# A change to a kernel

A Trainium2 kernel in raw Bass. Each change is traced through the code before it is run; then its result is given, and at the end why.

## The inputs

From the reference program:

~~~python
D_MODEL = 1024
BATCH = 1
SEQ = 256
DEPTH = 2
DEC_BATCH = 1
DEC_SEQ = 512
PAST_LEN = 128
F32 = jnp.float32
NORM_EPS = 1e-6
HEAD_DIM = 64
ROT_DIM = HEAD_DIM // 4
ROPE_THETA = 500000.0
A_PATTERNS = ((128, 1), (512, 4), (2048, 16))
A_GROUPS = len(A_PATTERNS)
A_HEADS = 6
A_WIDTH = A_HEADS * HEAD_DIM
A_QKV = A_GROUPS * A_WIDTH
B_HEADS = 4
B_HEAD_DIM = 128
B_WIDTH = B_HEADS * B_HEAD_DIM
B_CONV = 3
B_CHUNK = 64
C_HEADS = 4
C_QK_DIM = HEAD_DIM
C_V_DIM = 2 * C_QK_DIM
C_QK_WIDTH = C_HEADS * 2 * C_QK_DIM
C_WIDTH = C_HEADS * C_V_DIM
C_QBLK = 128
N_BRANCH = 3
BRANCH_WIDTH = A_WIDTH + B_WIDTH + C_WIDTH
D_FF = -(-8 * D_MODEL // (3 * 256)) * 256
IN_SPLITS = (A_QKV, A_QKV, A_QKV, B_WIDTH, B_WIDTH, B_WIDTH, 4 * B_HEADS,
             C_QK_WIDTH, C_QK_WIDTH, C_WIDTH, N_BRANCH * D_MODEL)
IN_COLS = sum(IN_SPLITS)
IN_OFFSETS = tuple(int(v) for v in np.cumsum(IN_SPLITS)[:-1])
kernel_name = "hybrid_dilated_mlstm_diffattn_encoder"
def setup_inputs(seed: int = 0) -> dict:
    key = jax.random.key(seed)
    ks = jax.random.split(key, 24)
    def nrm(k, shape, scale):
        return jax.random.normal(k, shape, F32) * scale
    def gain(k, shape):
        return 1.0 + 0.05 * jax.random.normal(k, shape, F32)
    forget_mask = jnp.array([0.0, 1.0, 0.0, 1.0], F32)[None, :, None]
    forget_init = jnp.linspace(3.0, 6.0, B_HEADS, dtype=F32)[None, None, :]
    return {
        "x_prompt": nrm(ks[0], (BATCH, SEQ, D_MODEL), 1.0),
        "x_sample": nrm(ks[1], (DEC_BATCH, DEC_SEQ, D_MODEL), 1.0),
        "norm1_g": gain(ks[2], (DEPTH, D_MODEL)),
        "w_in": nrm(ks[3], (DEPTH, D_MODEL, IN_COLS), D_MODEL ** -0.5),
        "a_qn_g": gain(ks[4], (DEPTH, HEAD_DIM)),
        "a_kn_g": gain(ks[5], (DEPTH, HEAD_DIM)),
        "b_conv_w": nrm(ks[6], (DEPTH, B_CONV, B_WIDTH), B_CONV ** -0.5),
        "b_conv_b": nrm(ks[7], (DEPTH, B_WIDTH), 0.02),
        "b_wq": nrm(ks[8], (DEPTH, B_HEADS, B_HEAD_DIM, B_HEAD_DIM), B_HEAD_DIM ** -0.5),
        "b_wk": nrm(ks[9], (DEPTH, B_HEADS, B_HEAD_DIM, B_HEAD_DIM), B_HEAD_DIM ** -0.5),
        "b_gate_bias": nrm(ks[10], (DEPTH, 4, B_HEADS), 0.1) + forget_mask * forget_init,
        "b_hn_g": gain(ks[11], (DEPTH, B_WIDTH)),
        "c_qn_g": gain(ks[12], (DEPTH, C_QK_DIM)),
        "c_kn_g": gain(ks[13], (DEPTH, C_QK_DIM)),
        "c_lambda": nrm(ks[14], (DEPTH, 4, C_QK_DIM), 0.1),
        "c_hn_g": gain(ks[15], (DEPTH, C_V_DIM)),
        "w_branch": nrm(ks[16], (DEPTH, BRANCH_WIDTH, D_MODEL), B_WIDTH ** -0.5),
        "w_out": nrm(ks[17], (DEPTH, D_MODEL, D_MODEL), D_MODEL ** -0.5),
        "norm2_g": gain(ks[18], (DEPTH, D_MODEL)),
        "w_ffn_in": nrm(ks[19], (DEPTH, D_MODEL, 2 * D_FF), D_MODEL ** -0.5),
        "w_ffn_out": nrm(ks[20], (DEPTH, D_FF, D_MODEL), D_FF ** -0.5),
    }
def setup_inputs(seed=0):
    import zlib
    import numpy as np
    out = dict(_drawn_inputs(seed))
    spreads = {}
    factors = {'a_qn_g': 8.0, 'a_kn_g': 8.0}
    for name, (base, spread) in spreads.items():
        noise = np.random.default_rng([zlib.crc32(name.encode()), seed]).standard_normal(out[name].shape)
        drawn = base * np.exp(spread * noise) if base else spread * noise
        out[name] = jnp.asarray(drawn.astype(out[name].dtype))
    for name, factor in factors.items():
        out[name] = (out[name] * factor).astype(out[name].dtype)
    return out
~~~

## The kernel

This version passes the check below. Parts that the changes do not touch are left out, as marked.

~~~python
from contextlib import ExitStack
import concourse.bass as bass
from concourse import mybir
import numpy as np
F32 = mybir.dt.float32
F32R = mybir.dt.float32r
ALU = mybir.AluOpType
ACT = mybir.ActivationFunctionType
AX_X = mybir.AxisListType.X
P = 128
D = 1024
KD = D // P
DEPTH = 2
SEQS = ((0, 2), (2, 4))
NT = 6
TOK = NT * P
HALF_TOK = TOK // 2
EPS = 1e-6
HD = 64
ROT = 8
A_H = 6
A_G = 3
A_W = A_H * HD
# ... lines 24 to 30 left out
GROUPS = FF_TILES // 2
# ... lines 32 to 39 left out
OUT_PART = A_W + 2 * A_H
# ... lines 41 to 60 left out
CHUNKS = chunk_list()
# ... lines 62 to 65 left out
def chunk_of(s):
    kind = s[0]
# ... lines 68 to 75 left out
    if kind == "branch":
        b, j = s[1], s[2] // 2
        return (C_BRANCH + j // 2, j % 2) if b == 0 else (C_BRANCH + 1 + b, j)
# ... lines 79 to 85 stand in the diff
        for s, (t0, n) in enumerate(SEQS):
            base = len(preps)
            for t in range(n + (g == 0)):
                preps.append((g, s, t if t < n else None, t))
# ... lines 90 to 93 left out
    for u in range(len(units) + 1):
        while loaded < len(preps) and (loaded < 3 or 1 + max(
                i for i, x in enumerate(units) if loaded - 3 in x[3]) <= u):
            order.append((("a_load", loaded), 0))
# ... lines 98 to 107 stand in the diff
def token_rows(g, s, t, halo):
    t0, n = SEQS[s]
# ... lines 110 to 135 left out
def mask_of(g, s, t):
    if g == 0:
        return slice(0, 3, 2) if t == 0 else slice(1, 4, 2) if t == SEQS[s][1] - 1 else slice(1, 3)
    m = {(1, 1): 4, (1, 0): 5, (2, 1): 6, (2, 0): 7}[g, s]
# ... lines 140 to 149 stand in the diff
    return order
C_UNITS = [(s, t, h) for s, (t0, n) in enumerate(SEQS) for t in range(n) for h in range(C_H)]
def c_order():
    order, u0, p0 = [(("c_lambda",), 0)], 0, 0
# ... lines 154 to 169 left out
C_PREPS = [(s, t) for s, (t0, n) in enumerate(SEQS) for t in range(n)]
def side_order():
    order = list(A_ORDER) + [(("a_merge", 0), 5)]
    for t in range(NT):
# ... lines 174 to 188 stand in the diff
def side_needs(s):
    kind = s[0]
    if kind == "a_load":
        return ("piece", 3 * PREPS[s[1]][0] + 3, 1) if PREPS[s[1]][0] < 2 else ("bc", 1)
    if kind == "b_rows":
# ... lines 194 to 201 stand in the diff
             ("first", 4), ("first", 5), ("norm", 1), ("rms", 3), ("first", 6), ("first", 7)]
    for t in range(4):
        steps += [("piece", 0, t), ("norm", t + 2)] + ([("rms", t + 4)] if t < 2 else []) + [("piece", 1, t)]
    steps += [("piece", 0, 4), ("piece", 0, 5), ("piece", 1, 4), ("piece", 1, 5)]
    dense = [("piece", 2, t) for t in range(NT)] + [("piece", c, t) for c in range(3, 9) for t in range(NT)]
# ... lines 207 to 218 stand in the diff
                since = 0
        else:
            assert not blocked, side[0]
            step = dense.pop(0)
# ... lines 223 to 237 left out
STEPS = schedule()
DENSE = [s for s in STEPS if s[0] in ("piece", "bc", "bg", "gate", "branch", "turn", "wout")]
INDEX = {s: n for n, s in enumerate(DENSE)}
DONE_AT = [1 + max(n for s, n in INDEX.items() if chunk_of(s)[0] == c) for c in range(len(CHUNKS))]
STAGED = [s for s in DENSE if s[0] in ("piece", "bc", "bg", "gate", "branch")]
# ... lines 243 to 247 left out
def split_plan():
    plan = {}
    for c in range(2, len(CHUNKS)):
        before = [s for s in DENSE[DONE_AT[c - 2]:] if chunk_of(s)[0] == c - 1]
        before = [s for s in before if INDEX[s] < min(n for x, n in INDEX.items() if chunk_of(x)[0] == c)]
# ... lines 253 to 259 left out
        self.eng, self.sem, self.n, self.base = eng, sem, 0, 0
# ... lines 261 to 265 left out
    def link(self, ins):
        self(ins)
        self.wait()
def build(nc, io):
    ctx = ExitStack()
    with ctx:
        def sb(name, shape, dt=F32):
            return ctx.enter_context(nc.sbuf_tensor(name, shape, dt))
        def sem(name):
            s = ctx.enter_context(nc.semaphore(name))
            sems.append(s)
            return s
        sems = []
        def dram(name, shape):
            return nc.dram_tensor(name, shape, F32, kind="Internal").ap()
# ... lines 281 to 289 left out
        x_save = dram("x_save", (TOK, D))
# ... lines 291 to 294 left out
        ident = sb("ident", [P, P])
# ... lines 296 to 300 left out
        a_gain = sb("a_gain", [P, 2, HD])
# ... lines 302 to 314 left out
        ps = ctx.enter_context(nc.psum_tensor("ps", [P, 8, 512], F32))
# ... lines 316 to 330 left out
        a_p = area("a", A_H * 2 * P)
        a_pt = area("a", A_H * 2 * P)
        a_o = area("a", 2 * OUT_PART).rearrange("p (r n) -> p r n", r=2)
# ... lines 334 to 353 left out
        g_lf = area("bg", 2 * TOK).rearrange("p (d n) -> p d n", d=2)
        g_f = area("bg", 2 * TOK).rearrange("p (d n) -> p d n", d=2)
# ... lines 356 to 362 left out
        c_at = area("c", 4 * P)
        c_o = area("c", C_W)
# ... lines 365 to 370 stand in the diff
        w_hi = sem("w_hi")
        w_lo = sem("w_lo")
# ... lines 373 to 376 left out
        gate_in = [sem(f"gate_in{i}") for i in range(2)]
        part_in = [sem(f"part_in{i}") for i in range(2)]
        act_c, dve_c = sem("act_chain"), sem("dve_chain")
        n_rstd, n_xn, n_tr, n_hi, n_lo = (sem(x) for x in ("n_rstd", "n_xn", "n_tr", "n_hi", "n_lo"))
        x_saved, x_back = sem("x_saved"), sem("x_back")
# ... lines 382 to 387 left out
        a_tr, a_qkt, a_sc, a_mx, a_pr = (sem(x) for x in ("a_tr", "a_qkt", "a_sc", "a_mx", "a_pr"))
        a_ptr, a_pta, a_ptd, a_pv, a_ov = (sem(x) for x in ("a_ptr", "a_pta", "a_ptd", "a_pv", "a_ov"))
# ... lines 390 to 392 left out
        bg_in, bg_abs, bg_ln, bg_scan, bg_col, bg_cols = (
            sem(x) for x in ("bg_in", "bg_abs", "bg_ln", "bg_scan", "bg_col", "bg_cols"))
        b_cin, b_win, b_vin = sem("b_cin"), sem("b_win"), sem("b_vin")
        b_conv, b_exp, b_u_s, b_qk, b_qke, b_bc, b_dg, b_dec, b_sc, b_wt, b_nd, b_h, b_sq, b_ssq, b_rs, b_fin = (
# ... lines 397 to 408 left out
        c_store = sem("c_store")
# ... lines 410 to 414 left out
        for u, (g, s, t, _) in enumerate(UNITS):
# ... lines 416 to 437 left out
        def decay(n, d, j):
            if d == 0:
                at = sum(n - i for i in range(j)) * P
                dm = b_d[:, 0, at:at + (n - j) * P]
                return dm, dm[:, 0:P]
            at = sum(i + 1 for i in range(j)) * P
            dm = b_d[:, 1, at:at + (j + 1) * P]
            return dm, dm[:, j * P:(j + 1) * P]
        def score_bank(nk, h):
# ... lines 447 to 452 stand in the diff
        with nc.Block() as block:
            @block.sync
            def _(sp):
                sp.dma_start(ident[:, :], io["t_ident"]).then_inc(start, 16)
                sp.dma_start(masks[:, :, :], io["t_masks"]).then_inc(start, 16)
                sp.dma_start(rope[:, :, :], io["t_rope"]).then_inc(start, 16)
                xp = io["x_prompt"].rearrange("b (t p) d -> p (b t) d", p=P)
                xs = io["x_sample"].rearrange("b (t p) d -> p (b t) d", p=P)
                sp.dma_start(x[:, 0:2, :], xp).then_inc(start, 16)
                sp.dma_start(x[:, 2:NT, :], xs).then_inc(start, 16)
                sp.wait_ge(start, 80)
            @block.vector
            def _(dve):
                dve.memset(eps[:, :], EPS)
        with nc.Fori(0, DEPTH) as layer:
            with nc.Block() as block:
# ... lines 469 to 479 left out
                def ffn(step_in, step_out, eng, tallies=()):
# ... lines 481 to 483 left out
                    turns = (GROUPS - 3) // 2
                    before = [t.n for t in tallies]
# ... lines 486 to 496 left out
                    step_out(0, GROUPS - 2, out_sub(GROUPS - 2), 1, "before last")
                    step_out(0, GROUPS - 1, out_sub(GROUPS - 2) + 2, 0, "last")
                @block.sync
# ... lines 500 to 508 stand in the diff
                        sp.dma_start(gate_bias[0:4, :], io["b_gate_bias"][layer].rearrange("k h -> h k"),
                                     allow_slow_non_contiguous=True
                                     ).then_inc(const_in, 16)
                        for j in range(3):
                            sp.dma_start(conv_w[:, j, :], io["b_conv_w"][layer, j].rearrange("(h c) -> c h", c=P),
                                         allow_slow_non_contiguous=True
                                         ).then_inc(const_in, 16)
                        sp.dma_start(conv_b[:, :], io["b_conv_b"][layer].rearrange("(h c) -> c h", c=P),
# ... lines 517 to 526 stand in the diff
                                sp.wait_ge(w_lo, n - RAW + 1)
                            sp.dma_start(wraw[:, n % RAW, 0:nk * w].rearrange("p (k n) -> p k n", k=nk),
                                         w_of[src][layer, :, k0:k0 + nk, col:col + w]
                                         ).then_inc(w_in_s[n % RAW], 16)
                    def sp_in(i, a0, base, par, kind):
                        for j in range(4):
                            r = (base + j) % RAW
                            sp.wait_ge(w_lo, 12 * i + (base + j - RAW + 1))
                            sp.dma_start(wraw[:, r, :].rearrange("p (k n) -> p k n", k=KD),
                                         w_gu[layer, j % 2, 2 * (2 * i + a0) + j // 2]).then_inc(w_in_s[r], 16)
                    def sp_out(i, a0, base, par, kind):
                        for j in range(2):
                            r = (base + j) % RAW
                            sp.wait_ge(w_lo, 12 * i + (base + j - RAW + 1))
                            sp.dma_start(wraw[:, r, :], w_dn[layer, 2 * (2 * i + a0) + j]).then_inc(w_in_s[r], 16)
# ... lines 542 to 544 left out
                def _(pool):
# ... lines 546 to 550 left out
                    def store_staged(step):
                        m = STAGE[step]
                        s = m % 2
                        if step[0] == "branch":
                            _, b, d = step
# ... lines 556 to 669 left out
                    def load_c(p):
# ... lines 671 to 673 left out
                        if p == 0:
                            pool.wait_ge(b_store, 16 * len(B_UNITS))
# ... lines 676 to 682 left out
                                       ).then_inc(c_lin, 16)
                        pool.dma_start(c_v[:, t, :], qkv_c[rows, 2, :]).then_inc(c_vin, 16)
# ... lines 685 to 692 stand in the diff
                        src = o_tok[b - 1, t * P:(t + 1) * P, :]
                        pool.dma_start(turn_in[:, t % 2, :], src).then_inc(t_in[t % 2], 16)
                    for step in STEPS:
# ... lines 696 to 741 left out
                        elif kind == "c_norm":
# ... lines 743 to 746 left out
                            pool.dma_start(o_tok[1, r0:r0 + P, :], c_o).then_inc(c_store, 16)
                            if p == SEQS[0][1] - 1:
# ... lines 749 to 764 stand in the diff
                def _(act):
                    chain = Tally(act, act_c)
                    nc.scalar.preload_act_table_set("natural_log_exp_and_others")
                    def split(c, n):
# ... lines 769 to 773 left out
                        act.activation(wh[:, half, j, 0:w], wraw[:, n % RAW, 0:w], ACT.Copy).then_inc(w_hi, 1)
# ... lines 775 to 801 left out
                    def dense(step):
# ... lines 803 to 831 left out
                        elif kind == "turn":
                            _, b, t = step
# ... lines 834 to 838 left out
                    def side_step(step):
                        kind = step[0]
                        if kind == "a_fold":
# ... lines 842 to 846 left out
                            act.activation(a_qk[:, r, :, :].rearrange("p i n -> p (i n)"), side[:, 0:2 * A_W],
                                           ACT.Copy).then_inc(a_qkt, 1)
                        elif kind == "a_score":
                            u = step[1]
                            nk = len(UNITS[u][3])
                            for h in range(A_H):
                                if h % (A_H // 2) == 0:
                                    act.wait_ge(a_mx, 2 * u + 1 + h // (A_H // 2))
                                pr = a_p[:, h * nk * P:(h + 1) * nk * P]
                                ins = act.activation(pr, pr, ACT.Exp, bias=unit_s[:, h:h + 1], scale=HD ** -0.5,
                                                     accum_out=a_o[:, u % 2, A_W + A_H + h:A_W + A_H + h + 1])
                            ins.then_inc(a_pr, 1)
                        elif kind == "a_turn":
# ... lines 860 to 866 stand in the diff
                            act.activation(m_w[:, 0:18], m_w[:, 0:18], ACT.Exp, scale=HD ** -0.5).then_inc(m_exp, 1)
                        elif kind == "b_gates":
                            act.wait_ge(bg_abs, 1)
                            chain.link(act.activation(g_f[0:4, :, :], g_f[0:4, :, :], ACT.Exp, scale=-1.0))
                            act.activation(g_f[0:4, :, :], g_f[0:4, :, :], ACT.Ln, bias=1.0).then_inc(bg_ln, 1)
# ... lines 872 to 1000 left out
                def _(dve):
# ... lines 1002 to 1018 left out
                    def norm(m):
# ... lines 1020 to 1022 left out
                        dve.tensor_tensor(xl[:, :, t * P:(t + 1) * P], blk, xh[:, :, t * P:(t + 1) * P].bitcast(F32),
                                          ALU.subtract).then_inc(n_lo, 1)
                    def normed_heads(step, pair):
                        _, c, t = step
                        i, m = HEADS[step], STAGE[step]
                        w, gain, q_k = (A_W, a_gain, c % 3) if c < 9 else (C_W, c_gain, c - C_C)
                        n = w // HD
                        heads = lambda ap: ap.rearrange("p (h c) -> p h c", c=HD)
                        dst, tab = heads(stage[:, m % 2, 0:w]), rope[:, t if t < SEQS[1][0] else t - SEQS[1][0], :]
# ... lines 1032 to 1038 stand in the diff
                        dve.tensor_tensor(dst, heads(pair[:, 0, 0:w]), head_s[:, 1, 0:n].unsqueeze(2).to_broadcast(
                            [P, n, HD]), ALU.mult).then_inc(h_scaled, 1)
                        dve.wait_ge(h_scaled, i + 1)
                        chain.link(dve.tensor_tensor(dst, dst, gain[:, q_k, :].unsqueeze(1).to_broadcast([P, n, HD]),
# ... lines 1043 to 1056 left out
                    def dense(step):
# ... lines 1058 to 1061 left out
                        elif kind == "branch":
                            _, b, d = step
# ... lines 1064 to 1069 left out
                            ins = dve.tensor_tensor(e2, ps_pair(n)[:, :, 0:HALF_TOK], e2, ALU.mult)
# ... lines 1071 to 1083 left out
                        elif kind == "turn":
                            _, b, t = step
# ... lines 1086 to 1088 left out
                            dve.tensor_tensor(lo[:, 0:k, t * P:(t + 1) * P],
                                              ps_pair(n)[:, 0, 0:k * P].rearrange("p (k n) -> p k n", k=k),
                                              hi[:, 0:k, t * P:(t + 1) * P].bitcast(F32), ALU.subtract
                                              ).then_inc(t_lo, 1)
# ... lines 1093 to 1099 stand in the diff
                    def side_step(step):
                        kind = step[0]
                        if kind == "a_score":
                            u = step[1]
                            g, s, t, pr = UNITS[u]
                            nk = len(pr)
# ... lines 1106 to 1111 left out
                            for h in range(A_H):
                                if h == A_H // 2:
                                    chain.wait()
                                    dve.tensor_scalar(unit_s[:, 0:h], a_o[:, u % 2, A_W:A_W + h], -HD ** -0.5, None,
                                                      ALU.mult).then_inc(a_mx, 1)
# ... lines 1117 to 1122 left out
                            dve.tensor_scalar(unit_s[:, A_H // 2:A_H], a_o[:, u % 2, A_W + A_H // 2:A_W + A_H],
                                              -HD ** -0.5, None, ALU.mult).then_inc(a_mx, 1)
                        elif kind == "a_turn":
# ... lines 1126 to 1136 stand in the diff
                            mi = m_in[:, t % 2, :, :]
                            if t >= 2:
                                dve.wait_ge(d_done, INDEX["turn", 0, t - 2] + 1)
# ... lines 1140 to 1158 left out
                            dve.tensor_tensor(m_o[:, t % 2, :].rearrange("p (h c) -> p h c", h=A_H), m_sc[:, 0],
                                              m_sc[:, 2], ALU.add).then_inc(m_out, 1)
                        elif kind == "b_gates":
                            dve.wait_ge(d_done, INDEX["turn", 0, NT - 1] + 1)
                            chain(dve.memset(g_zero, 0.0))
                            dve.wait_ge(bg_in, 64)
                            for d in range(2):
                                for k, v in enumerate((g_li, g_lf)):
                                    chain(dve.tensor_scalar(v[0:4, d, :], v[0:4, d, :], gate_bias[0:4, 2 * d + k:2 * d + k + 1],
                                                            None, ALU.add))
                            chain.wait()
# ... lines 1170 to 1179 stand in the diff
                                    def rv(ap):
                                        v = ap[0:4, d, sl]
# ... lines 1182 to 1211 left out
                        elif kind == "b_decay":
# ... lines 1213 to 1216 left out
                            for d in range(2):
                                for j in range(n):
                                    bank = side[:, 512 * (2 + d):512 * (2 + d) + 512]
                                    ins = dve.tensor_tensor(decay(n, d, j)[1], bank[:, j * P:(j + 1) * P],
                                                            masks[:, 1 + d, :], ALU.add)
                            ins.then_inc(b_dg, 1)
                        elif kind == "b_score":
# ... lines 1224 to 1228 left out
                            for j in range(n):
                                f, b = decay(n, 0, j)[0], decay(n, 1, j)[0]
                                dve.tensor_tensor(f, side[:, 512 * j + j * P:512 * j + n * P], f, ALU.mult)
                                ins = dve.tensor_tensor(b, side[:, 512 * j:512 * j + (j + 1) * P], b, ALU.mult)
# ... lines 1233 to 1369 left out
                def _(pe):
# ... lines 1371 to 1381 left out
                    def dense(step):
# ... lines 1383 to 1412 left out
                        elif kind == "turn":
# ... lines 1414 to 1418 left out
                            for k in range(MIX_ROWS[b][1]):
                                src = m_o[:, t % 2, k * P:(k + 1) * P] if b == 0 else turn_in[:, t % 2, k * P:(k + 1) * P]
                                mm = pe.transpose(pair[:, 0, k * P:(k + 1) * P], src, ident[:, :])
                            mm.then_inc(d_done, 1)
                    def wide_product(pair, half, j, nk, w_row, at, cols, sh, sl):
                        for k in range(nk):
                            sl_ = slice(k * w_row + at, k * w_row + at + cols)
                            for w, acts in ((wh, (sh, sl)), (wl, (sh,))):
                                for a, v in enumerate(acts):
                                    for q in range(2):
                                        mm = pe.matmul(pair[0:cols, q, 0:HALF_TOK], w[:, half, j, sl_],
# ... lines 1430 to 1433 left out
                    def norm(m):
# ... lines 1435 to 1437 left out
                        for k in range(KD):
                            at = 1024 * (m % 2) + k * P
                            mm = pe.transpose(side[:, at:at + P], xn[:, m % 2, k * P:(k + 1) * P], ident[:, :])
                        mm.then_inc(n_tr, 1)
                    def side_step(step):
                        kind = step[0]
                        if kind == "a_fold":
                            p = step[1]
                            r = p % 3
# ... lines 1447 to 1453 stand in the diff
                            if p:
                                pe.wait_ge(a_qkt, p)
                            for i in range(6):
                                mm = pe.transpose(side[:, i * P:(i + 1) * P],
                                                  a_in[:, r, i // 3, (i % 3) * P:(i % 3 + 1) * P], ident[:, :])
                            mm.then_inc(a_tr, 1)
                        elif kind == "a_score":
# ... lines 1461 to 1467 stand in the diff
                                for i, p in enumerate(pr):
                                    mm = pe.matmul(score_bank(len(pr), h)[:, i * P:(i + 1) * P],
                                                   a_qk[b:b + HD, pr[0] % 3, h // 2, :],
                                                   a_qk[b:b + HD, p % 3, 3 + h // 2, :], start=True, stop=True)
                            mm.then_inc(a_sc, 1)
# ... lines 1473 to 1481 stand in the diff
                            g, s, t, pr = UNITS[u]
                            nk = len(pr)
                            pe.wait_ge(a_pta, u + 1)
                            pe.wait_ge(a_ptd, u + 1)
# ... lines 1486 to 1492 stand in the diff
                        elif kind == "b_columns":
                            pe.wait_ge(bg_scan, 4)
                            for i, src in enumerate((g_li, g_f)):
                                for d in range(2):
                                    for t in range(NT):
                                        at = 48 * i + 24 * d + 4 * t
                                        mm = pe.transpose(side[:, at:at + 4], src[0:4, d, t * P:(t + 1) * P],
                                                          ident[0:4, 0:4])
                            mm.then_inc(bg_col, 1)
# ... lines 1502 to 1515 left out
                        elif kind == "b_decay":
# ... lines 1517 to 1521 left out
                            for d in range(2):
                                mm = pe.matmul(side[:, 512 * (2 + d):512 * (2 + d) + n * P],
# ... lines 1524 to 1657 left out
    arrays, io = {}, {}
# ... lines 1659 to 1662 left out
        io[name] = nc.dram_tensor(f"in_{name}", a.shape, _mybir.dt.from_np(a.dtype), kind="ExternalInput").ap()
    for name, shape in _OUTS:
        io[name] = nc.dram_tensor(f"out_{name}", shape, F32, kind="ExternalOutput").ap()
# ... lines 1666 to 1668 left out
~~~

## The check

Each version is built for the chip and then run in the instruction-level simulator with its race detector on. The run must end, and the outputs must be finite and agree with the reference within bounds. A version can fail by a data race, a semaphore race, a deadlock, NaN or inf, wrong values, a read of memory that it has not written, or a refusal by the build. The simulator fills memory that was never written with NaN and refuses most reads of bytes that still belong to an earlier tile. The race detector takes semaphore waits and drains, with what follows from them, as order. Queue order serves between TensorE's matmuls and transposes, except in the row-tile case below; on another engine it does not order a compute instruction's write after an earlier compute instruction's read, whatever the distance. It also counts as data races, when nothing orders them, two engines on one PSUM bank and 32-partition quadrant, reads included; two matmuls from different row tiles of one tiling mode into one bank and quadrant; and two Pool instructions in which different Q7 cores both read or both write the same 16 partitions, the cores being counted from each operand's start partition. A wait on an engine's compute instruction covers its earlier compute instructions. Most reads of SBUF or PSUM bytes last written under another tensor's name are refused, padding included.

## Change 1, to the kernel above

~~~diff
--- before.py
+++ after.py
@@ -79,7 +79,7 @@
     if kind == "wout":
         return C_OUT + s[2], None
     return None, None
-GAP_A, GAP_B, GAP_C, ROUND = (1, 2, 4, 2.5), (4, 6, 4), (4, 6), 0.5
+GAP_A, GAP_B, GAP_C, ROUND = (1, 2, 4, 2.5), (4, 6, 4), (4, 5), 0.5
 def prep_list():
     order, preps, units = [], [], []
     for g in range(A_G):
@@ -98,10 +98,17 @@
             loaded += 1
         if u == len(units):
             break
+        early = folded > units[u][3][-1]
         while folded <= units[u][3][-1]:
-            order.append((("a_fold", folded), GAP_A[0]))
+            order.append((("a_fold", folded), 8 if preps[folded][0] == 0 and preps[folded][3] == 0 else GAP_A[0]))
             folded += 1
-        order += [(("a_score", u), GAP_A[1]), (("a_turn", u), GAP_A[2]), (("a_out", u), GAP_A[3])]
+        order.append((("a_score", u), 0 if early else GAP_A[1]))
+        if len(units[u][3]) == 1 and u + 1 < len(units):
+            order += [(("a_fold", folded), GAP_A[2]), (("a_turn", u), 0)]
+            folded += 1
+        else:
+            order.append((("a_turn", u), GAP_A[2]))
+        order.append((("a_out", u), GAP_A[3]))
     return preps, units, order
 PREPS, UNITS, A_ORDER = prep_list()
 LAST_USE = [1 + max(u for u, x in enumerate(UNITS) if p in x[3]) for p in range(len(PREPS))]
@@ -140,10 +147,10 @@
     return slice(m, m + 1)
 B_UNITS = [(s, h) for s in range(2) for h in range(B_H)]
 def b_order():
-    order = [(("b_rows",), 0), (("b_gates",), 4), (("b_scan", 0), 6), (("b_scan", 1), 5), (("b_columns",), 6),
+    order = [(("b_rows",), 0), (("b_gates",), 8), (("b_scan", 0), 6), (("b_scan", 1), 8), (("b_columns",), 9),
              (("b_conv", 0), 0)]
     for u in range(len(B_UNITS)):
-        order += [(("b_qk", u), GAP_B[0]), (("b_decay", u), 0)]
+        order += [(("b_qk", u), GAP_B[0] if u else 12), (("b_decay", u), 0)]
         if u + 1 < len(B_UNITS):
             order.append((("b_conv", u + 1), 0))
         order += [(("b_score", u), GAP_B[1]), (("b_out", u), GAP_B[2])]
@@ -174,15 +181,14 @@
         order += [(("a_merge", t + 1), 0)] if t + 1 < NT else []
         order.append((("turn", 0, t), 6))
     order += b_order() + [(("turn_load", 1, 0), 0), (("turn_load", 1, 1), 0)] + c_order()
-    turns = [("turn", b, t) for b in (1, 2) for t in range(NT)]
-    for i, turn in enumerate(turns):
-        order.append((turn, 2))
-        if i + 2 < len(turns):
-            order.append((("turn_load",) + turns[i + 2][1:], 0))
     return order
 def dense_cost(s):
     if s[0] == "piece":
         return 3.9 if s[1] < 9 else 5.2
+    if s[0] == "turn":
+        return 0.8
+    if s[0] == "turn_load":
+        return 0
     if s[0] == "branch":
         return 0.97 * MIX_ROWS[s[1]][1]
     return 7.7
@@ -194,8 +200,6 @@
         return ("piece", C_C, 0)
     if kind == "c_lambda":
         return ("gate", 0, 0)
-    if kind == "turn" and s[1] > 0:
-        return ("gate", 2, KD - 1) if s[1] == 1 else ("branch", 0, KD - 1)
     return None
 def schedule():
     steps = [("rms", 0), ("first", 0), ("first", 1), ("rms", 1), ("first", 2), ("first", 3), ("norm", 0), ("rms", 2),
@@ -207,12 +211,36 @@
     dense += [("bc", h) for h in range(B_H)] + [("bg",)]
     dense += [("piece", c, t) for c in range(C_BVO, C_GATE) for t in range(NT)]
     dense += [("gate", b, d) for b in range(3) for d in range(KD)]
-    dense += [("branch", b, d) for b in range(3) for d in range(KD)]
+    for d in range(KD):
+        dense.append(("branch", 0, d))
+        if d < NT:
+            dense.append(("turn", 1, d))
+        if d + 2 < NT:
+            dense.append(("turn_load", 1, d + 2))
+    dense += [("branch", b, d) for b in (1, 2) for d in range(KD)]
     side, gone, since = side_order(), set(), 0
-    while dense or side:
+    late = [("turn_load", 2, 0), ("turn_load", 2, 1)]
+    for t in range(NT):
+        late += [("turn", 2, t)] + ([("turn_load", 2, t + 2)] if t + 2 < NT else [])
+    loaded_at = {}
+    while dense or side or late:
+        if late:
+            kind, _, t = late[0]
+            free = ("turn", 1, NT - 1) in gone and ("c_norm", t) in gone
+            if kind == "turn":
+                free = free and ("branch", 0, KD - 1) in gone and (
+                    len(steps) >= loaded_at[t] + 4 or not side and not dense)
+                free = free or (not side and dense[0] == ("branch", 2, 0))
+            if free:
+                if kind == "turn_load":
+                    loaded_at[t] = len(steps)
+                steps.append(late.pop(0))
+                gone.add(steps[-1])
+                continue
         ready = bool(side) and (side_needs(side[0][0]) is None or side_needs(side[0][0]) in gone)
         d = dense[0] if dense else None
-        blocked = d is None or (d[0] == "branch" and ("turn", d[1], NT - 1) not in gone)
+        blocked = d is None or (d[0] == "branch" and ("turn", d[1], NT - 1) not in gone) or (
+            d[0] == "turn" and ("b_out", len(B_UNITS) - 1) not in gone)
         if ready and (blocked or since + ROUND * dense_cost(d) * (side[0][1] > 0) >= side[0][1]):
             step, gap = side.pop(0)
             if gap:
@@ -365,6 +393,7 @@
         turn_in = wide[:, :].rearrange("p (r n) -> p r n", r=2)
         side = ps[:, 4:8, :].rearrange("p b n -> p (b n)")
         const_in = sem("const_in")
+        a_gain_in = sem("a_gain_in")
         gain1_in = sem("gain1_in")
         gain2_in = sem("gain2_in")
         w_in_s = [sem(f"w_loaded{r}") for r in range(RAW)]
@@ -447,6 +476,10 @@
             per = 4 // nk
             at = 512 * (nk * (h % 2) + h // 2 // per) + P * nk * (h // 2 % per)
             return side[:, at:at + nk * P]
+        def turned(nk):
+            return 0 if nk == 2 else 1024
+        def unit_out(u):
+            return 1536 if len(UNITS[u][3]) == 2 else 1024
         def ps_pair(n):
             return ps[:, 2 * (n % 2):2 * (n % 2) + 2, :]
         start = ctx.enter_context(nc.semaphore("start"))
@@ -500,9 +533,9 @@
                 def _(sp):
                     bc = lambda ap: ap.partition_broadcast(P)
                     sp.dma_start(wide[:, :], bc(io["norm1_g"][layer])).then_inc(gain1_in, 16)
+                    sp.dma_start(a_gain[:, 0, :], bc(io["a_qn_g"][layer])).then_inc(a_gain_in, 16)
+                    sp.dma_start(a_gain[:, 1, :], bc(io["a_kn_g"][layer])).then_inc(a_gain_in, 16)
                     def small_loads():
-                        sp.dma_start(a_gain[:, 0, :], bc(io["a_qn_g"][layer])).then_inc(const_in, 16)
-                        sp.dma_start(a_gain[:, 1, :], bc(io["a_kn_g"][layer])).then_inc(const_in, 16)
                         sp.dma_start(c_gain[:, 0, :], bc(io["c_qn_g"][layer])).then_inc(const_in, 16)
                         sp.dma_start(c_gain[:, 1, :], bc(io["c_kn_g"][layer])).then_inc(const_in, 16)
                         sp.dma_start(c_hgain[:, :], bc(io["c_hn_g"][layer])).then_inc(const_in, 16)
@@ -517,10 +550,11 @@
                                      allow_slow_non_contiguous=True
                                      ).then_inc(const_in, 16)
                         sp.dma_start(lam_c[:, :], io["t_lam"][layer]).then_inc(const_in, 16)
-                        sp.dma_start(x_save.rearrange("(t p) d -> p t d", p=P), x).then_inc(x_saved, 16)
                     for c, (kind, subs) in enumerate(CHUNKS):
-                        if c == 1:
+                        if c == 2:
                             small_loads()
+                        if c == 3:
+                            sp.dma_start(x_save.rearrange("(t p) d -> p t d", p=P), x).then_inc(x_saved, 16)
                         for j, (src, k0, nk, col, w) in enumerate(subs):
                             n = FIRST_SUB[c] + j
                             if n >= RAW:
@@ -685,8 +719,8 @@
                     def load_turn(b, t):
                         if b == 1 and t == 0:
                             pool.wait_ge(b_store, 16 * len(B_UNITS))
-                        if b == 2 and t == 0:
-                            pool.wait_ge(c_store, 16 * NT)
+                        if b == 2:
+                            pool.wait_ge(c_store, 16 * (t + 1))
                         if b == 2 or t >= 2:
                             before = ("turn", b, t - 2) if t >= 2 else ("turn", 1, t + NT - 2)
                             pool.wait_ge(d_done, INDEX[before] + 1)
@@ -749,16 +783,18 @@
                                 load_c(p + 1)
                         elif kind == "turn_load":
                             load_turn(*step[1:])
+                        elif kind == "branch" and step[1] == 2 and 1 <= step[2] <= NT:
+                            t = step[2] - 1
+                            pool.dma_start(x[:, t, :], x_save[t * P:(t + 1) * P, :]).then_inc(x_back, 16)
                         elif step == ("branch", 2, 0):
                             pool.wait_ge(d_done, INDEX["turn", 2, NT - 1] + 1)
                             pool.dma_start(wide[:, :], io["norm2_g"][layer].partition_broadcast(P)
                                            ).then_inc(gain2_in, 16)
-                            pool.dma_start(x, x_save.rearrange("(t p) d -> p t d", p=P)).then_inc(x_back, 16)
                     for sem_, total in [(a_loaded[i], loads[i]) for i in range(3)] + [
                             (m_loaded[0], NT // 2), (m_loaded[1], NT // 2), (bg_in, 4),
                             (b_cin, len(B_UNITS)), (b_win, 3), (b_vin, 2 * len(B_UNITS)), (b_store, len(B_UNITS)),
                             (c_lamin, 1), (c_lin, NT), (c_vin, NT), (c_store, NT), (t_in[0], NT), (t_in[1], NT),
-                            (gain2_in, 1), (x_back, 1), (gate_in[0], 12), (gate_in[1], 12), (part_in[0], 4),
+                            (gain2_in, 1), (x_back, NT), (gate_in[0], 12), (gate_in[1], 12), (part_in[0], 4),
                             (part_in[1], 4)]:
                         pool.wait_ge(sem_, 16 * total)
                 @block.scalar
@@ -860,7 +896,8 @@
                             u = step[1]
                             nk = len(UNITS[u][3])
                             act.wait_ge(a_ptr, u + 1)
-                            act.activation(a_pt[:, 0:512 * nk], side[:, 0:512 * nk], ACT.Copy).then_inc(a_pta, 1)
+                            at = turned(nk)
+                            act.activation(a_pt[:, 0:512 * nk], side[:, at:at + 512 * nk], ACT.Copy).then_inc(a_pta, 1)
                         elif kind == "a_merge":
                             t = step[1]
                             act.wait_ge(m_dif, t + 1)
@@ -1032,7 +1069,9 @@
                         dve.wait_ge(h_sq, i + 1)
                         dve.tensor_reduce(head_s[:, 0, 0:n], heads(pair[:, 1, 0:w]), AX_X, ALU.add).then_inc(h_ss, 1)
                         if i == 0:
-                            dve.wait_ge(const_in, 16 * 11)
+                            dve.wait_ge(a_gain_in, 32)
+                        if i == 2 * NT:
+                            dve.wait_ge(const_in, 16 * 9)
                         if m >= 2:
                             dve.wait_ge(stored[m % 2], 16 * (m // 2))
                         dve.wait_ge(h_rstd, i + 1)
@@ -1093,7 +1132,7 @@
                         elif kind == "wout":
                             _, t, h = step
                             if (t, h) == WOUT[0]:
-                                dve.wait_ge(x_back, 16)
+                                dve.wait_ge(x_back, 16 * NT)
                             dve.wait_ge(d_done, n + 1)
                             xx = x[:, t, h * 512:(h + 1) * 512]
                             dve.tensor_tensor(xx, ps_pair(n)[:, 0, :], xx, ALU.add).then_inc(x_new, 1)
@@ -1126,11 +1165,13 @@
                             u = step[1]
                             nk = len(UNITS[u][3])
                             dve.wait_ge(a_ptr, u + 1)
-                            dve.tensor_copy(a_pt[:, 512 * nk:768 * nk], side[:, 512 * nk:768 * nk]).then_inc(a_ptd, 1)
+                            at = turned(nk)
+                            dve.tensor_copy(a_pt[:, 512 * nk:768 * nk], side[:, at + 512 * nk:at + 768 * nk]
+                                            ).then_inc(a_ptd, 1)
                         elif kind == "a_out":
                             u = step[1]
                             dve.wait_ge(a_pv, u + 1)
-                            dve.tensor_copy(a_o[:, u % 2, 0:A_W], side[:, 1536:1536 + A_W]).then_inc(a_ov, 1)
+                            dve.tensor_copy(a_o[:, u % 2, 0:A_W], side[:, unit_out(u):unit_out(u) + A_W]).then_inc(a_ov, 1)
                         elif kind == "a_merge":
                             t = step[1]
                             dve.wait_ge(m_loaded[t % 2], 16 * (t // 2 + 1))
@@ -1170,10 +1211,11 @@
                             dve.scalar_tensor_tensor(g_f[0:4, :, :], g_lf[0:4, :, :], -1.0, g_lf[0:4, :, :], ALU.mult,
                                                      ALU.max).then_inc(bg_abs, 1)
                             chain.link(dve.tensor_scalar(g_lf[0:4, :, :], g_lf[0:4, :, :], 0.0, None, ALU.min))
-                            dve.wait_ge(bg_ln, 1)
-                            chain.link(dve.tensor_tensor(g_lf[0:4, :, :], g_lf[0:4, :, :], g_f[0:4, :, :],
-                                                         ALU.subtract))
                         elif kind == "b_scan":
+                            if step[1] == 0:
+                                dve.wait_ge(bg_ln, 1)
+                                chain.link(dve.tensor_tensor(g_lf[0:4, :, :], g_lf[0:4, :, :], g_f[0:4, :, :],
+                                                             ALU.subtract))
                             for d in (step[1],):
                                 for t0, n in SEQS:
                                     sl = slice(t0 * P, (t0 + n) * P)
@@ -1447,7 +1489,10 @@
                             pe.wait_ge(a_loaded[r], 16 * A_LOADS[p])
                             if A_EDGES[p]:
                                 pe.wait_ge(a_edge, A_EDGES[p])
-                            u = len([1 for k in STEPS[:STEPS.index(step)] if k[0] == "a_out"])
+                            before = [k[0] for k in STEPS[:STEPS.index(step)]]
+                            u = before.count("a_out")
+                            if "a_score" in before:
+                                pe.wait_ge(a_mx, 2 * before.count("a_score"))
                             if u:
                                 pe.wait_ge(a_pta, u)
                                 pe.wait_ge(a_ptd, u)
@@ -1461,7 +1506,7 @@
                             u = step[1]
                             g, s, t, pr = UNITS[u]
                             pe.wait_ge(a_qkt, pr[-1] + 1)
-                            if u:
+                            if u and len(pr) == 2:
                                 pe.wait_ge(a_ov, u)
                             for h in range(A_H):
                                 b = HD * (h % 2)
@@ -1473,9 +1518,12 @@
                         elif kind == "a_turn":
                             u = step[1]
                             nk = len(UNITS[u][3])
+                            at = turned(nk)
                             pe.wait_ge(a_pr, u + 1)
+                            if nk == 1:
+                                pe.wait_ge(a_ov, u)
                             for i in range(A_H * nk):
-                                mm = pe.transpose(side[:, i * P:(i + 1) * P], a_p[:, i * P:(i + 1) * P], ident[:, :])
+                                mm = pe.transpose(side[:, at + i * P:at + (i + 1) * P], a_p[:, i * P:(i + 1) * P], ident[:, :])
                             mm.then_inc(a_ptr, 1)
                         elif kind == "a_out":
                             u = step[1]
@@ -1486,7 +1534,8 @@
                             for h in range(A_H):
                                 for i, p in enumerate(pr):
                                     at = (h * nk + i) * P
-                                    mm = pe.matmul(side[:, 1536 + h * HD:1536 + (h + 1) * HD], a_pt[:, at:at + P],
+                                    o = unit_out(u) + h * HD
+                                    mm = pe.matmul(side[:, o:o + HD], a_pt[:, at:at + P],
                                                    a_in[:, p % 3, 2, h * HD:(h + 1) * HD], start=(i == 0),
                                                    stop=(i == nk - 1))
                             mm.then_inc(a_pv, 1)
~~~

### Trace

1. Hunks in order.
- GAP_C, `prep_list`, `b_order`: gaps change, and in single-key units a fold moves between score and turn.
- `side_order`, `dense_cost`, `side_needs`, `schedule`: branch 1 turns become dense, branch 2 turns a `late` list.
- `a_gain_in` is a new semaphore; `turned` and `unit_out` choose PSUM columns.
- SP: `a_gain` loads first, small loads at chunk 2, `x_save` at chunk 3.
- Pool: `c_store` waited per tile; `x` restored in six DMAs, `x_back` total NT.
- ACT, DVE, PE: `a_turn` and `a_out` use the new columns. DVE also changes `const_in` to 9, `x_back` to 16*NT, and moves the `g_lf` subtraction into `b_scan` 0.
- PE: `a_fold` waits `a_mx`; the `a_ov` wait leaves single-key scores and enters single-key turns.

2. Unit numbering. Group 0 makes 3 + 5 preps, 0 to 7. `mask_of` gives two masks per unit there, so units 0 to 5 have nk=2. Groups 1 and 2 have one mask, so nk=1: preps 8 to 19, units 6 to 17. The lines that append `units` are left out, but these shapes agree with both.

3. Is a fold ever placed before its load? At u=6 prep 8 is folded first, then prep 9 after score 6. Load 9 needs prep 6 finished, last used by unit 5, and 1+5 <= 6 holds. Load 10 follows at the same u. At u=7 the added fold is 10, present; load 11 needs unit 6 done and appears at u=7. At u=16 the added fold is 19, and u=17 is excluded by `u + 1 < len(units)`. Prep 11's load reuses slot 2, freed by unit 6's output, long before fold 11 at u=8. No ring cycle arises.

4. PSUM banks of `side`. For nk=2 scores start at 0, 1024, 256, 1280, 512, 1536, filling four banks; turns use 0..1535 and output 1536. For nk=1 even heads sit at 0, 128, 256 and odd at 512, 640, 768: banks 0 and 1. Turns use 1024..1791, banks 2 and 3, and output 1024..1407, bank 2. A fold uses 0..767, banks 0 and 1.

5. Can fold 9 hit banks that DVE still reads for score 6? One `a_score` per unit gives two `a_mx` increments; with seven scores before, PE waits `2 * before.count("a_score")` = 14. The second `a_mx` of unit 6 comes after its DVE work, and a wait on an engine's compute instruction covers its earlier compute instructions. This also separates the 64-row score matmuls from the full-row transposes.

6. Does score 7 overwrite fold 9's result, or fold 10's? Score 7 uses prep 9 and waits `a_qkt >= 10`, fold 9's ACT copy, which reads 0..767. Fold 10 then follows score 7 on PE behind `a_mx >= 16`. Its ACT copy goes to `a_qk` slot 1, last used by prep 7; that copy follows the transposes through `a_tr`, if the unseen ACT lines wait as the name says. The current prep is in slot 0.

7. Is the dropped `a_ov` wait needed by score 6? Unit 5's output is at 1536, bank 3; score 6 touches banks 0 and 1. Unit 5's turn in banks 0 to 2 was read before `a_out` 5, which waits `a_pta` and `a_ptd` at 6. Turn 6 waits `a_ov >= 6` before touching bank 3. At u=7 it waits 7 before overwriting bank 2. Within a unit, `a_out` writes bank 2 only after both readers are counted.

8. ACT reads 1024..1535, bank 2, while DVE reads 1536..1791, bank 3: disjoint banks. ACT's `a_pt` write waits `a_ptr >= u+1`, a PE instruction after `a_out` u-1, so old PE reads are done. The accumulation groups in the output bank run one head after another, so there is no interleaved `start`. The Trainium skill states that `first_mm` clears bits over the whole bank but not the data, so finished heads keep their sums.

9. Could DVE have relied on PE's removed wait for `a_p` or `unit_s`? DVE's own earlier `a_out` u-1 waited `a_pv`, which follows turn u-1 on PE, itself behind `a_pr`. That orders both buffers without `a_ov`. Hand-over to branch B: `b_columns` waits `bg_scan` 4, which DVE raises after copying unit 17's output.

10. Constants. Remaining `const_in` loads: two `c_gain`, `c_hgain`, `gate_bias`, three `conv_w`, `conv_b`, `lam_c` = 9. Pieces 0 and 1 supply 12 normed steps, so i=12 is piece 3, tile 0, before any C gain or B gate use on DVE. `a_gain_in` at 32 is the full total of two DMAs. Any other engines' waits on `const_in` would be in lines left out; no printed line waits 11.

11. Can the later `x_save` starve something? It is issued before chunk 3's weights and waits on nothing. The first A load is scheduled after `("piece", 3, 1)`. The `x_saved` waits themselves are left out, and nothing printed asks for it earlier. The step-by-step SP chain through chunk 2 needs only earlier splits.

12. Schedule of branch 1. `turn` (1,0) is blocked until `b_out` 7 is gone. The two following `turn_load` entries have gap 0 and no need, so they pop before any dense step. Then `turn` (1,d) precedes `turn_load` (1,d+2), whose `d_done` wait names turn d: always earlier. All gates precede branch 0, so dropping `("gate", 2, KD - 1)` keeps the order.

13. Schedule of branch 2. `late` is load 0, load 1, turn 0, load 2, and so on; every load precedes its turn, and `loaded_at[t]` exists. A turn needs `("branch", 0, KD - 1)`. When `side` is empty and `branch` (2,0) is next, the override frees it; `dense[0]` on an empty list is shielded by `not side and not dense`. The key `("c_norm", t)` matches Pool's use of `p`, though the unpacking line is left out.

14. `c_store >= 16*(t+1)` with a shared semaphore: could a later store's engines fill the count? All stores read the single `c_o`, so reuse should serialise them; the line guarding that reuse is left out. Pool issues store t before load (2,t). Slot reuse at t<2 still waits turns (1,4) and (1,5).

15. `x` restore. Pool waits turn (2,5) at branch (2,0), then issues tiles at (2,1)..(2,6), t=0..5. The only DVE wait is for all 96, a full sum, so partial increments cannot satisfy it early. These steps precede `wout`.

16. The moved subtraction keeps DVE order: the `min` is linked in `b_gates`, `bg_ln` is waited at `b_scan` 0 before the linked subtraction, and scan 1 follows it.

17. No fault is found on printed lines. The riskiest access is the fold into banks 0 and 1 between score and turn, closed by `pe.wait_ge(a_mx, 2 * before.count("a_score"))`; next is `c_store`, resting on unseen `c_o` reuse. The version is expected to pass.

Verdict before the run: it passes the check (chance of passing: 80 in 100).

### Result

The version passed the check.

## Why change 1 passed

A near version deadlocked:

~~~text
DeadlockException: Deadlock detected!
simulate(): machine quiescent with 7 timeline(s) still parked — deadlock:
  Core 0: PL waits for an instruction of its own.
  The program has branches, so an instruction said to be still to come may never run.
  Core 0: PL is stuck at I-1560 (EventSemaphore, just before kernel.py:715): c_store (Sem201) is 32 and must be >= 96. PL I-1504 (DMACopy, kernel.py:768) adds 16 on each pass of its loop, and PL is stuck in that loop at I-1560; 5 more instructions would add to it.
[cut]
~~~

From that version to this one (the hunks that bear on the fault; 14 others are left out):

~~~diff
--- before.py
+++ after.py
@@ -707,6 +720,6 @@
                         if b == 1 and t == 0:
                             pool.wait_ge(b_store, 16 * len(B_UNITS))
-                        if b == 2 and t == 0:
-                            pool.wait_ge(c_store, 16 * NT)
+                        if b == 2:
+                            pool.wait_ge(c_store, 16 * (t + 1))
                         if b == 2 or t >= 2:
                             before = ("turn", b, t - 2) if t >= 2 else ("turn", 1, t + NT - 2)
~~~

One place where this change can break is the shared `c_store` count, now that branch 2 loads run while branch C is unfinished. Before the change, `side_order` put all of `c_order()` ahead of the branch 2 turns, so a Pool wait for `16 * NT` = 96 came after all six stores.

The new `late` list frees `("turn_load", 2, t)` once it heads the list and `("turn", 1, NT - 1)` and `("c_norm", t)` are gone. Pool takes `STEPS` in order and also issues the stores, through `pool.dma_start(o_tok[1, r0:r0 + P, :], c_o).then_inc(c_store, 16)`.

The near version has the early loads but keeps `if b == 2 and t == 0:` with `16 * NT`. Its message says "PL waits for an instruction of its own": `c_store` is 32 and must be >= 96. Two stores had counted, and the missing ones stand behind the wait on the same queue.

The passing version waits `pool.wait_ge(c_store, 16 * (t + 1))`. With `("c_norm", t)` required first, stores 0 to t, t + 1 of them, are issued before that wait, so it can always be met. The deciding rule comes from the code and the message: a queue cannot pass a wait whose increments it issues later.

The near version differs from the passing one in 14 other hunks, which are not printed. Its run stopped at `c_store`, so it says nothing about those.

The trace in hindsight. The forecast was right. Step 14 decided it, with "Pool issues store t before load (2,t)"; step 13 supplied the gate on `("c_norm", t)`. Neither said that the old total of 96 would hang with the early loads, and step 17 ranked the `a_mx` wait above this one.



Steps 2, 6, 10, 11, 13 and 14 leaned in part on left-out lines: the unit lists, ACT's fold wait, any other `const_in` waits, the `x_saved` waits, the unpacking of `p`, and the reuse of `c_o`. The pass settles these for the simulator and its race detector, including whether a later store could fill `c_store` early; a chip was not run.

To carry over. When a load is moved ahead of some stores that its own queue issues, recount its wait on their semaphore: the threshold must not exceed what the stores placed before it can add, and must still cover the store that it reads.
